# A change to a kernel

A Trainium2 kernel in raw Bass. Each change is traced through the code before it is run; then its result is given, and at the end why.

## The inputs

From the reference program:

~~~python
D_MODEL = 1024
BATCH = 1
SEQ = 1024
DEPTH = 1
N_HEADS_ATTN = 8
N_KV_HEADS = 2
GQA_GROUP = N_HEADS_ATTN // N_KV_HEADS
HEAD_DIM = 64
D_ATTN = N_HEADS_ATTN * HEAD_DIM
D_KV = N_KV_HEADS * HEAD_DIM
N_CONV_GROUPS = 8
D_CONV = D_MODEL - D_ATTN
CONV_WIDTH = 3
CMP_BLOCK = 32
CMP_STRIDE = 16
CMP_HIDDEN = 2 * HEAD_DIM
SEL_BLOCK = 64
SEL_TOPK = 16
WINDOW = 512
Q_CHUNK = 64
D_FF = 2816
FFN_CONV_WIDTH = 3
EPS = 1e-6
NEG = -1e30
BIG = 1e30
PROJ_WIDTHS = [D_ATTN] + [D_KV] * 6 + [3 * N_HEADS_ATTN] + [D_CONV] * 3
W_IN_COLS = sum(PROJ_WIDTHS)
kernel_name = "hymba_nsa_shortconv_convffn"
_drawn_inputs = setup_inputs
def setup_inputs(seed: int = 0) -> dict:
    key = jax.random.key(seed)
    ks = jax.random.split(key, 24)
    nrm = lambda k, shape, s: jax.random.normal(k, shape, jnp.float32) * s
    gain = lambda k, shape: 1.0 + 0.02 * jax.random.normal(k, shape, jnp.float32)
    L = DEPTH
    return {
        "x": nrm(ks[0], (BATCH, SEQ, D_MODEL), 1.0),
        "norm_mix_g": gain(ks[1], (L, D_MODEL)),
        "w_in": nrm(ks[2], (L, D_MODEL, W_IN_COLS), D_MODEL ** -0.5),
        "pos_ck": nrm(ks[3], (L, CMP_BLOCK, HEAD_DIM), 0.1),
        "w_ck1": nrm(ks[4], (L, CMP_BLOCK * HEAD_DIM, CMP_HIDDEN), (CMP_BLOCK * HEAD_DIM) ** -0.5),
        "w_ck2": nrm(ks[5], (L, CMP_HIDDEN, HEAD_DIM), CMP_HIDDEN ** -0.5),
        "pos_cv": nrm(ks[6], (L, CMP_BLOCK, HEAD_DIM), 0.1),
        "w_cv1": nrm(ks[7], (L, CMP_BLOCK * HEAD_DIM, CMP_HIDDEN), (CMP_BLOCK * HEAD_DIM) ** -0.5),
        "w_cv2": nrm(ks[8], (L, CMP_HIDDEN, HEAD_DIM), CMP_HIDDEN ** -0.5),
        "conv_mix_w": nrm(ks[9], (L, CONV_WIDTH, D_CONV), CONV_WIDTH ** -0.5),
        "norm_out_attn_g": gain(ks[10], (L, D_ATTN)),
        "norm_out_conv_g": gain(ks[11], (L, D_CONV)),
        "w_out": nrm(ks[12], (L, D_ATTN + D_CONV, D_MODEL), (D_ATTN + D_CONV) ** -0.5),
        "norm_ffn_g": gain(ks[13], (L, D_MODEL)),
        "w_gate": nrm(ks[14], (L, D_MODEL, D_FF), D_MODEL ** -0.5),
        "w_up": nrm(ks[15], (L, D_MODEL, D_FF), D_MODEL ** -0.5),
        "ffn_conv_w": nrm(ks[16], (L, FFN_CONV_WIDTH, D_FF), FFN_CONV_WIDTH ** -0.5),
        "ffn_conv_b": nrm(ks[17], (L, D_FF), 0.01),
        "w_down": nrm(ks[18], (L, D_FF, D_MODEL), D_FF ** -0.5),
        "norm_final_g": gain(ks[19], (D_MODEL,)),
    }
def setup_inputs(seed=0):
    import zlib
    import numpy as np
    out = dict(_drawn_inputs(seed))
    spreads = {}
    factors = {'pos_ck': 8.0,
     'norm_out_attn_g': 14.555,
     'norm_out_conv_g': 14.884,
     'norm_ffn_g': 4.824,
     'ffn_conv_b': 28.11,
     'norm_final_g': 8.034}
    for name, (base, spread) in spreads.items():
        noise = np.random.default_rng([zlib.crc32(name.encode()), seed]).standard_normal(out[name].shape)
        drawn = base * np.exp(spread * noise) if base else spread * noise
        out[name] = __import__('jax').numpy.asarray(drawn.astype(out[name].dtype))
    for name, factor in factors.items():
        out[name] = (out[name] * factor).astype(out[name].dtype)
    return out
~~~

## The kernel

This version passes the check below. Parts that the changes do not touch are left out, as marked.

~~~python
import numpy as np
import concourse.bass as bass
from concourse import mybir
from contextlib import ExitStack
F32 = mybir.dt.float32
F32R = mybir.dt.float32r
BF16 = mybir.dt.bfloat16
ALU = mybir.AluOpType
ACT = mybir.ActivationFunctionType
AX = mybir.AxisListType
P = 128
D = 1024
T = 1024
KT = D // P
TT = T // P
BANK = 512
HALVES = T // BANK
HEADS, KV, DH = 8, 2, 64
GROUP = HEADS // KV
DFF = 2816
FT = DFF // P
CMP_BLOCK, CMP_STRIDE = 32, 16
# ... lines 23 to 29 left out
EPS = 1e-6
# ... lines 31 to 39 left out
PAIRS = FT // 2
# ... lines 41 to 44 left out
P_GMIX, P_GOUT, P_GFFN, P_GFIN = 0, 8, 16, 24
# ... lines 46 to 57 left out
class Steps:
    def __init__(self, eng, sem):
        self.eng, self.sem, self.base, self.local, self.stack = eng, sem, 0, 0, []
    def add(self, ins):
# ... lines 62 to 73 left out
SEL, CMP, WIN = 0, 1, 2
# ... lines 75 to 101 left out
T_RING, T_BANK, O_BANK = 3, 4, 7
# ... lines 103 to 118 left out
FILL_PARTS, FILL_W = 4, T // 4
# ... lines 120 to 158 left out
def hybrid_layer(nc, xT, w_units, w_cmp1, w_cmp2, params_d, consts_d, masks_d, alibi_q, alibi_k, outT):
    with ExitStack() as ctx:
# ... lines 161 to 188 left out
        small = sb("small", [P, 56])
# ... lines 190 to 208 left out
        PS = ctx.enter_context(nc.psum_tensor("PS", [P, 8, BANK], F32))
        def par(c, n=1):
            return params[:, c:c + n] if isinstance(c, int) else params[:, bass.ds(c, n)]
# ... lines 212 to 221 left out
        KCMP, KSEL, KWIN, KEYS = 0, CW, CW + T, CW + 2 * T
# ... lines 223 to 315 left out
        x1_in, out_done = sem("x1_in"), sem("out_done")
# ... lines 317 to 320 left out
        ss_ready, ss_read, rt_ready, inv_rms_ready, rb_ready = (sem("ss_ready"), sem("ss_read"), sem("rt_ready"),
                                                             sem("inv_rms_ready"), sem("rb_ready"))
# ... lines 323 to 359 left out
        down_done, down_added = sem("down_done"), sem("down_added")
        x2sq_ready, acc2_ready, out_ready = sem("x2sq_ready"), sem("acc2_ready"), sem("out_ready")
        def at(base, coef, i, k):
            return (base + k) % RING, (base + k) // RING + (coef // RING) * i + 1, base + k + coef * i
        def norm_sums(acc, column=0, whole=True, bank=6):
# ... lines 365 to 378 left out
        def norm_dve(dve, steps, m, width, parts=1, bank=6):
# ... lines 380 to 386 left out
            nc.vector.tensor_scalar(small[:, 0:8], sums, 1.0 / width, EPS, ALU.mult, ALU.add).then_inc(ss_read, 1)
            dve.wait_ge(rt_ready, m + 1 + (m > 1))
            newton(steps).then_inc(inv_rms_ready, 1)
        def newton(steps, at=slice(0, 8)):
            v, root, r, rr, vrr, f, out = (small[:, c:c + 8][:, at] for c in (0, 8, 16, 32, 40, 48, 24))
            for ins in (lambda: nc.vector.reciprocal(r, root),
                        lambda: nc.vector.tensor_tensor(rr, r, r, ALU.mult),
                        lambda: nc.vector.tensor_tensor(vrr, rr, v, ALU.mult),
                        lambda: nc.vector.tensor_scalar(f, vrr, -0.5, 1.5, ALU.mult, ALU.add)):
                steps.add(ins())
                steps.settle()
            return nc.vector.tensor_tensor(out, f, r, ALU.mult)
# ... lines 399 to 402 left out
        def load(sp, base, coef, i, k):
            slot, held, n = at(base, coef, i, k)
            sp.wait_ge(unit_lo, n - RING + 1)
            src = w_units[n] if isinstance(n, int) else w_units[bass.ds(n, 1), :, :].rearrange("o p n -> (o p) n")
            cols = unit_cols(n)
            sp.dma_start(raw[:, slot, cols], src[:, cols]).then_inc(unit_in[slot], 16)
        def split_hi(act, base, coef, i, k, free=False):
# ... lines 410 to 413 left out
            cols = unit_cols(n)
            nc.scalar.activation(wh[:, slot, cols], raw[:, slot, cols], ACT.Copy).then_inc(unit_hi, 1)
        def split_lo(dve, base, coef, i, k, free=False):
# ... lines 417 to 420 left out
            cols = unit_cols(n)
            nc.vector.tensor_tensor(wl[:, slot, cols], raw[:, slot, cols], f32(wh[:, slot, cols]), ALU.subtract)\
                .then_inc(unit_lo, 1)
        def unit_tile(slot, p, hi, lo, kt, first, end):
            w_h, w_l = wh[:, slot, kt * P:(kt + 1) * P], wl[:, slot, kt * P:(kt + 1) * P]
            for h in range(HALVES):
                out, cols = PS[:, 2 * p + h, :], slice(h * BANK, (h + 1) * BANK)
                nc.tensor.matmul(out, w_h, hi(kt)[:, cols], start=first, stop=False)
                nc.tensor.matmul(out, w_h, lo(kt)[:, cols], start=False, stop=False)
            for h in range(HALVES):
                out, cols = PS[:, 2 * p + h, :], slice(h * BANK, (h + 1) * BANK)
# ... lines 432 to 450 left out
        ACC = F1[:, 4, :]
        SQ = [F1[:, 13, :], F1[:, 14, :]]
        LEFT, RIGHT = slice(0, BANK), slice(BANK, 2 * BANK)
        def half_of(h):
            return slice(h * BANK, (h + 1) * BANK)
        PRODUCTS = (("A11", "B11"), ("S2", "T2"), ("S1", "T1"), ("S3", "T3"), ("A12", "B21"), ("A22", "T4"), ("S4", "B22"))
        PRODUCT_BANK = (0, 1, 2, 1, 0, 3, 2)
        NP = len(PRODUCTS)
# ... lines 459 to 466 left out
        def operand(name, k, part):
# ... lines 468 to 476 left out
            return n(k + 4 * (name[1] == "2"))[:, RIGHT if name[2] == "2" else LEFT]
        def block_of(m, name):
            if name[0] == "S":
                return F1[:, X1 + 4 + int(name[1]) - 1, RIGHT]
# ... lines 481 to 483 left out
            return F1[:, X1 + 4 + b, LEFT] if m % 2 else raw[:, b // 2, half_of(b % 2)]
        def product_slot(w, n):
            s = (n + FIRST_SLOT) % SLOTS
            return w[:, s // 2, half_of(s % 2)]
        U3, U2 = raw[:, 2, LEFT], raw[:, 2, RIGHT]
        def folded(p, part):
            return 2 + 4 * (p - 1) + part
        DOWN = (("A11", "B11"), ("S1", "T1"), ("S2", "T2"), ("S4", "B22"), ("S3", "T3"), ("A12", "B21"), ("A22", "T4"))
        STEPS_DOWN = NP * PAIRS
        TAIL_K = 4
        HALF_D = KT // 2
        D1, D3 = F1[:, 4, LEFT], F1[:, 4, RIGHT]
        D2, D4 = PBm[:, 1024:1024 + BANK], PBm[:, 1024 + BANK:2048]
        def down_weight(w, v):
            return product_slot(w, NP * MATRICES + v)
        def down_raw(v):
            return raw[:, v % 4 // 2, half_of(v % 2)]
        def a_raw(n):
            return F1[:, X1 + 6 + n % 4 // 2, half_of(n % 2)]
        def a_part(n, part):
            s = n % 24
            return (R2[:, s, :] if s < 8 else R1[:, s - 8, :])[:, half_of(part)]
# ... lines 506 to 512 stand in the diff
        def final_add(n):
            return ADDS_OF_U2 + n + 1
        def square_slot(n):
            return SQ[n // 2 % 2][:, half_of(n % 2)]
        def acc2_count(n):
            h, k = divmod(n, KT)
            return sum(KT - 1 - s for s in TAIL_SUMS[:h]) + max(0, min(k, KT - 1 - TAIL_SUMS[h]))
        act_dram = nc.dram_tensor("gated", (NP, PAIRS, P, BANK), F32).ap()
        s_dram = nc.dram_tensor("weight_sums", (PAIRS, P, 4 * BANK), F32).ap()
# ... lines 522 to 528 left out
        def a_free(eng, n):
            if n < 8:
                eng.wait_ge(p_done, NP * (MATRICES - 1) + 3)
            elif n < 24:
# ... lines 533 to 535 left out
        def split_in_step(v):
            if v == 0:
                return [2, 3]
            if v == STEPS_DOWN - 5:
# ... lines 540 to 543 left out
        def _(sp):
# ... lines 545 to 567 left out
            for f in range(FILLS + 1):
                e, quarter = divmod(f, FILL_PARTS)
# ... lines 570 to 572 left out
                if f < FILLS:
                    if f > 1:
                        sp.wait_ge(fill_out, 16 * (f - 1))
                    sp.dma_start(fill_x[:, f % 2, :], xT[FILLED + e][:, fill_cols(quarter)]).then_inc(x_in[f % 2], 16)
                if f:
                    e, quarter = divmod(f - 1, FILL_PARTS)
                    sp.wait_ge(t_used, F_OF[f - 1] + 1)
                    sp.dma_start(part_dram[e][:, fill_cols(quarter)], fill_x[:, (f - 1) % 2, :]).then_inc(fill_out, 16)
# ... lines 581 to 595 left out
            def load_blocks(m, row):
                src = w_units[PAIR0 + 2 * m + row]
                if m == 1:
                    sp.dma_start(fill_blocks[:, 2 * row:2 * row + 2, :], src.rearrange("p (a b) -> p a b", a=2)).then_inc(blocks_in[1], 16)
# ... lines 600 to 602 left out
                else:
                    sp.dma_start(raw[:, row, :], src).then_inc(blocks_in[0], 16)
            def store_a(p, e, count):
                done = a_last if p == PAIRS - 1 else a_out
                sp.wait_ge(a_ready, count)
                if e:
                    sp.dma_start(act_dram[3][p], SA[1][:, LEFT]).then_inc(done, 16)
                    sp.dma_start(act_dram[5][p], SA[1][:, RIGHT]).then_inc(done, 16)
                else:
                    sp.dma_start(act_dram[0][p], SA[0][:, RIGHT]).then_inc(done, 16)
# ... lines 613 to 626 left out
            def load_down(v):
# ... lines 628 to 633 left out
                if name[0] == "S":
                    src = s_dram[k][:, (int(name[1]) - 1) * BANK:int(name[1]) * BANK]
                else:
                    src = w_units[DOWN0 + 2 * k + (name[2] == "2")][:, RIGHT if name[1] == "2" else LEFT]
                sp.dma_start(down_raw(v), src).then_inc(down_in[v % 4], 16)
            def load_a(n):
# ... lines 640 to 644 left out
                if n == 0:
                    sp.wait_ge(a_out, 48 * (PAIRS - 1))
                if n == PAIRS - 1:
                    sp.wait_ge(a_last, 48)
                if n == PAIRS:
                    sp.wait_ge(dt_out, 32 * (PAIRS - 1))
                if n == 2 * PAIRS - 1:
                    sp.wait_ge(dt_last, 32)
                sp.dma_start(a_raw(n), act_dram[q][k]).then_inc(a_in[n % 4], 16)
            sp.wait_ge(ws_out[0], 16 * ((PAIRS + 1) // 2))
            sp.wait_ge(ws_out[1], 16 * (PAIRS // 2))
# ... lines 656 to 659 left out
            for e in (1, 0):
                store_a(PAIRS - 1, e, folded(PAIRS - 1, 4 - e))
            for v in range(4, STEPS_DOWN):
                load_down(v)
                load_a(v)
                if 6 <= v < 6 + KT:
                    if v == 6:
                        sp.wait_ge(p_done, NP * MATRICES)
                        sp.wait_ge(a_last, 48)
                        sp.wait_ge(dt_made, 4 * PAIRS)
                    sp.dma_start(x2(v - 6), x1_dram[v - 6]).then_inc(x1_back, 16)
# ... lines 671 to 680 stand in the diff
            nc.gpsimd.memset(F1[:, ACCY, :], 0.0).then_inc(acc_clear, 1)
            pool.dma_start(masks[:, :], masks_d).then_inc(masks_in, 16)
            def load_weights(p):
                at = 4 * (p % 2)
                pool.dma_start(W2[:, at:at + 2, :], w_units[DOWN0 + 2 * p:DOWN0 + 2 * p + 2].rearrange("u p n -> p u n"))\
                    .then_inc(ws_in[p % 2], 16)
            def weight_sums(p):
                at = 4 * (p % 2)
                a11, a21, a12, a22 = (W2[:, at + n, cols] for n in (0, 1) for cols in (LEFT, RIGHT))
                s1, s2, s3, s4 = (W2[:, at + n, cols] for n in (2, 3) for cols in (LEFT, RIGHT))
# ... lines 691 to 693 left out
                nc.gpsimd.tensor_tensor(s1, a21, a22, ALU.add).then_inc(ws_made, 1)
# ... lines 695 to 701 left out
                if p + 2 < PAIRS:
# ... lines 703 to 708 left out
            for i in range(CONV_T):
                pool.wait_ge(conv_ready, i + 1)
                nc.gpsimd.tensor_tensor(F1[:, CT_S, :], F1[:, CT_S, :], F1[:, R_S, :], ALU.mult).then_inc(tapr_ready, 1)
# ... lines 712 to 714 left out
            pool.wait_ge(rb_ready, 2)
            for kv, c in ((0, P_POSK), (1, P_POSV)):
                nc.gpsimd.tensor_copy(RUNS[kv][:, :, :, CW], par(c, LEAD).rearrange("p (r o) -> p r o", o=1).broadcast_to([P, LEAD, KV])).then_inc(pos_in, 1)
                nc.gpsimd.tensor_copy(RUNS[kv][:, :, :, CW + 1:], par(c + LEAD, LEAD).rearrange("p (r o q) -> p r o q", o=1, q=1)
                                       .broadcast_to([P, LEAD, KV, 3])).then_inc(pos_in, 1)
            def query_tiles(g, half, h):
                tiles = slice(half * TT // 2, (half + 1) * TT // 2)
                return F1[0:DH, Q0 + 2 * g + h // 2, :].rearrange("p (i q) -> p i q", q=P)[:, tiles, :]
            def queries_again(g, half, h):
                src = query_tiles(g, half, h)
                nc.gpsimd.tensor_scalar(QB[half][0:DH, :, h, :], src, DH ** -0.5, None, ALU.mult).then_inc(qb_even, 1)
            def queries(g, half, h):
                src = query_tiles(g, half, h)
                if g:
                    pool.wait_ge(sc_ready, FREE_Q[1 + half])
                nc.gpsimd.tensor_scalar(QA[half][0:DH, :, h, :], src, DH ** -0.5, None, ALU.mult).then_inc(qp_hi, 1)
# ... lines 731 to 752 left out
            def gate_weights(n, which, h, count):
                g, i, _ = BLOCKS[n]
                part = lambda ap: ap.rearrange("p (b h) -> p b h", b=3)[:, which, h:h + count]
# ... lines 756 to 768 left out
            def weigh_compressed(n):
# ... lines 770 to 774 left out
                nc.gpsimd.tensor_tensor(e, e, weights(n, CMP, 0, GROUP).rearrange("p (h o) -> p h o", o=1)
                                        .broadcast_to([P, GROUP, CW]), ALU.mult).then_inc(ec_ready, 1)
# ... lines 777 to 784 left out
            nc.gpsimd.memset(ACC, 0.0).then_inc(acc_clear, 1)
# ... lines 786 to 798 left out
            def spread_silu(n, e):
                pool.wait_ge(silu_ready, n)
                nc.gpsimd.tensor_tensor(SA[e], SA[e], RB, ALU.mult).then_inc(sr_ready, 1)
            def sum_of(m, j):
# ... lines 803 to 810 left out
                if j == 1:
                    nc.gpsimd.tensor_tensor(a("S1"), a("A21"), a("A22"), ALU.add).then_inc(s_made, 1)
# ... lines 813 to 820 left out
            def act_sums(p):
# ... lines 822 to 824 left out
                nc.gpsimd.tensor_tensor(D1, SA[0][:, LEFT], SA[0][:, RIGHT], ALU.subtract).then_inc(dt_made, 1)
                nc.gpsimd.tensor_tensor(D3, SA[1][:, LEFT], SA[0][:, LEFT], ALU.subtract).then_inc(dt_made, 1)
                pool.wait_ge(dt_made, 4 * p + 1)
                nc.gpsimd.tensor_tensor(D2, SA[1][:, LEFT], D1, ALU.subtract).then_inc(dt_made, 1)
                pool.wait_ge(dt_made, 4 * p + 3)
                nc.gpsimd.tensor_tensor(D4, SA[1][:, RIGHT], D2, ALU.subtract).then_inc(dt_made, 1)
                pool.wait_ge(dt_made, 4 * p + 4)
                done = dt_last if p == PAIRS - 1 else dt_out
# ... lines 833 to 845 left out
                if m + 2 < MATRICES:
                    for j in range(1, 5):
                        sum_of(m + 2, j)
                spread_silu(m + 3, 1)
                spread_silu(m + 4, 0)
            act_sums(PAIRS - 1)
# ... lines 852 to 858 stand in the diff
                        nc.gpsimd.tensor_tensor(acc, square_slot(n - 1), square_slot(n), ALU.add).then_inc(acc2_ready, 1)
# ... lines 860 to 865 stand in the diff
                act.wait_ge(x_in[k], 16)
                nc.scalar.activation(h_hi(k), F1[:, k, :], ACT.Copy, scale=par(P_GMIX + k)).then_inc(g_hi, 1)
            def plain_square(k):
                if k > 2:
                    act.wait_ge(acc_ready, k - 2)
                dst = F1[:, 10, :] if k == 0 else F1[:, 8 + k % 2, :]
                nc.scalar.activation(dst, F1[:, k, :], ACT.Square).then_inc(sq_ready, 1)
# ... lines 873 to 882 left out
            act.wait_ge(rb_ready, 1)
            nc.scalar.activation(F1[:, R_S, :], pair(3), ACT.Copy).then_inc(r_ready, 1)
            nc.scalar.activation(F1[:, R2_S, :], pair(3), ACT.Square).then_inc(r_ready, 1)
            with act.Fori(0, CONV_T) as i:
                split_hi(act, 3, 3, i, 0)
                act.wait_ge(cu_ready, i + 1)
                nc.scalar.activation(F1[:, CT_S, :], F1[:, CU_S, :], ACT.Copy, scale=par(P_CONV + 3 * i + 2))\
# ... lines 890 to 892 left out
                nc.scalar.activation(F1[:, SQ_S, :], F1[:, bass.ds(Y0 + i, 1), :].rearrange("p o t -> p (o t)"),
                                     ACT.Square).then_inc(ysq_ready, 1)
# ... lines 895 to 897 left out
            act.wait_ge(ws_out[0], 16 * ((PAIRS + 1) // 2))
            act.wait_ge(ws_out[1], 16 * (PAIRS // 2))
# ... lines 900 to 921 left out
            def keys(g, half, part):
                rows, cols = slice(half * DH, (half + 1) * DH), slice(part * BANK, (part + 1) * BANK)
                nc.scalar.activation(KA[g][rows, KSEL + half * T:KSEL + (half + 1) * T][:, cols], F1[rows, K0 + 2 * g, cols],
                                     ACT.Copy).then_inc(k_hi, 1)
            def queries(g, half, h):
                tiles, rows = slice(half * TT // 2, (half + 1) * TT // 2), slice((h % 2) * DH, (h % 2 + 1) * DH)
                if g:
                    act.wait_ge(sc_ready, FREE_Q[1 + half])
                src = F1[rows, Q0 + 2 * g + h // 2, :].rearrange("p (i q) -> p i q", q=P)[:, tiles, :]
                nc.scalar.activation(QA[half][rows, :, h, :], src, ACT.Copy, scale=DH ** -0.5).then_inc(q_hi, 1)
                if h % 2:
                    nc.scalar.activation(QB[half][0:DH, :, h, :], src, ACT.Copy, scale=DH ** -0.5).then_inc(qb_odd, 1)
# ... lines 934 to 940 left out
            def values_hi(piece):
                act.wait_ge(vt_ready, 1)
                turned = pair(2).rearrange("p (j b d) -> p b j d", b=2, d=DH)
                for dst, b, tiles in VALUE_PIECES[piece]:
                    nc.scalar.activation(dst[:, :, 0:DH], turned[:, b, tiles, :], ACT.Copy).then_inc(v_hi, 1)
# ... lines 946 to 988 left out
            def split_step(s):
                n, br, j = STEPS[s]
                cols = turned_cols(br)
# ... lines 992 to 1049 left out
            def next_hi(d):
                nc.scalar.activation(n_hi(d), F1[:, X1 + d, :], ACT.Copy, scale=par(P_GFFN + d)).then_inc(n_hi_ready, 1)
            def residual_square(d):
# ... lines 1053 to 1055 left out
                nc.scalar.activation(SQ[0], F1[:, X1 + d, :], ACT.Square).then_inc(x1sq_ready, 1)
            def scaled(k):
                nc.scalar.activation(F1[:, X1 + k, :], F1[:, X1 + k, :], ACT.Copy, scale=par(P_GFFN + k)).then_inc(xg_ready, 1)
# ... lines 1059 to 1094 left out
            act.wait_ge(rb_ready, 3)
# ... lines 1096 to 1142 left out
            def a_split(n):
                act.wait_ge(a_in[n % 4], 16 * (n // 4 + 1))
                a_free(act, n)
                nc.scalar.activation(a_part(n, 0), a_raw(n), ACT.Copy).then_inc(da_hi, 1)
# ... lines 1147 to 1163 left out
            def squares(steps):
                for n in steps:
                    h, k = divmod(n, KT)
                    act.wait_ge(down_added, final_add(n))
                    if n > 3:
                        act.wait_ge(acc2_ready, acc2_count(max(n - 4, KT * ((n - 4) // KT) + 1)))
# ... lines 1170 to 1176 stand in the diff
                for n in split_in_step(v):
                    down_split(n)
                    a_split(n)
                if q == 4 and 4 <= k < 8:
                    squares([k - 4])
                if q == 5 and 1 <= k < 5:
                    squares([k + 3])
                if q == 6 and 1 <= k < 5:
# ... lines 1185 to 1192 stand in the diff
            def plain_lo(k):
                dve.wait_ge(g_hi, k + 1)
                nc.vector.scalar_tensor_tensor(h_lo(k), F1[:, k, :], par(P_GMIX + k), f32(h_hi(k)), ALU.mult, ALU.subtract)\
                    .then_inc(g_lo, 1)
            def plain_sum(k):
                dve.wait_ge(sq_ready, k + 1)
                if k > 1:
                    dve.wait_ge(acc_ready, k - 1)
                nc.vector.tensor_tensor(F1[:, 10, :], F1[:, 10, :], F1[:, 8 + k % 2, :], ALU.add).then_inc(acc_ready, 1)
            dve.wait_ge(params_in, 16)
            for k in range(KT):
# ... lines 1204 to 1206 left out
                elif k > RING:
# ... lines 1208 to 1211 left out
            norm_dve(dve, steps, 0, D)
            def evac(base, coef, i, k, slot):
                _, _, n = at(base, coef, i, k)
                dve.wait_ge(unit_done, n + 1)
                nc.vector.tensor_tensor(slot, pair((base + k) % 3), F1[:, R_S, :], ALU.mult).then_inc(qkv_ready, 1)
            dve.wait_ge(r_ready, 2)
            dve.wait_ge(acc_clear, 1)
            with dve.Fori(0, CONV_T) as i:
                steps.enter(i, CONV_T, 1)
# ... lines 1221 to 1223 left out
                nc.vector.tensor_tensor(F1[:, U_S, :], pair(0), F1[:, R2_S, :], ALU.mult).then_inc(u_ready, 1)
                dve.wait_ge(u_ready, i + 1)
                dve.wait_ge(unit_done, 3 * i + 2)
                nc.vector.tensor_tensor(cu, pair(1), F1[:, U_S, :], ALU.mult).then_inc(cu_ready, 1)
# ... lines 1228 to 1238 left out
                nc.vector.tensor_tensor(y, pair(2), tap, ALU.mult).then_inc(y_ready, 1)
                dve.wait_ge(ysq_ready, i + 1)
                nc.vector.tensor_tensor(F1[:, ACCY, :], F1[:, ACCY, :], F1[:, SQ_S, :], ALU.add).then_inc(accy_ready, 1)
# ... lines 1242 to 1246 left out
            dve.wait_ge(rb_ready, 2)
            for k in range(CONV_T):
                nc.vector.scalar_tensor_tensor(F1[:, Y0 + k, :], F1[:, Y0 + k, :], par(P_GOUT + 4 + k), pair(3),
                                               ALU.mult, ALU.mult).then_inc(yn_ready, 1)
# ... lines 1251 to 1265 left out
            def position_bias(kv):
# ... lines 1267 to 1269 left out
                nc.vector.tensor_tensor(hidc[:, kv, :, :], hidc[:, kv, :, :], HIDDEN[kv][:, 0], ALU.add).then_inc(posb_ready, 1)
            def gate_lo():
                slot, _, n = at(GATE_UNIT, 0, 0, 0)
                part = lambda ap, half: ap.rearrange("p (k c) -> p k c", c=P)[:, :, half * 3 * HEADS:(half + 1) * 3 * HEADS]
# ... lines 1274 to 1311 left out
            def keys(g, half, part):
                rows, other = slice(half * DH, (half + 1) * DH), slice((1 - half) * DH, (2 - half) * DH)
                cols = slice(KSEL + half * T + part * BANK, KSEL + half * T + (part + 1) * BANK)
# ... lines 1315 to 1318 left out
            def queries(g, half, h):
                tiles, e = slice(half * TT // 2, (half + 1) * TT // 2), h % 2
# ... lines 1321 to 1374 left out
            def over_compressed(n):
                _, i, _ = BLOCKS[n]
                cols = slice(CMP * GROUP, (CMP + 1) * GROUP)
# ... lines 1378 to 1387 left out
            def split_step(s):
                n, br, j = STEPS[s]
                cols = turned_cols(br)
# ... lines 1391 to 1458 left out
            def residual(d):
                split_lo(dve, OUT0 + d + 2, 0, 0, 0)
                dve.wait_ge(unit_done, OUT0 + d + 1)
                x1 = F1[:, X1 + d, :]
# ... lines 1463 to 1494 left out
            def taps(n, f, e, count):
# ... lines 1496 to 1501 left out
                nc.vector.scalar_tensor_tensor(T1[e][:, 2:], gate[:, 0:T - 2], par(P_FCW + 3 * f), T1[e][:, 2:],
                                               ALU.mult, ALU.add).then_inc(taps_ready, 1)
            def first_gate(e):
                dve.wait_ge(unit_done, FFN0 + 2 * e + 1)
                nc.vector.tensor_tensor(GR[e], pair(2 * e), RB, ALU.mult).then_inc(gr_ready, 1)
            def first_up(e):
                dve.wait_ge(unit_done, FFN0 + 2 * e + 2)
                dve.wait_ge(sr_ready, e + 1)
                nc.vector.tensor_tensor(SA[e], SA[e], pair(2 * e + 1), ALU.mult).then_inc(a_ready, 1)
# ... lines 1511 to 1526 left out
            def sum_u2(m):
                dve.wait_ge(p_done, NP * m + 2)
                dve.wait_ge(s1_made, m + 1)
                nc.vector.tensor_tensor(U2, PS[:, 4 * (m % 2) + 1, :], U3, ALU.add).then_inc(u2_made, 1)
            def sum_u3(m):
                dve.wait_ge(p_done, NP * m + 4)
                dve.wait_ge(u2_made, m + 1)
                nc.vector.tensor_tensor(U3, PS[:, 4 * (m % 2) + 1, :], U3, ALU.add).then_inc(u3_made, 1)
            def sum_c(m, quarter):
                e, at = quarter
                out = GR[e][:, at]
                if quarter == C22:
                    dve.wait_ge(u3_made, m + 1)
                    ins = nc.vector.tensor_tensor(out, PS[:, 4 * (m % 2) + 2, :], U3, ALU.add)
                elif quarter == C21:
                    dve.wait_ge(p_done, NP * m + 6)
                    ins = nc.vector.tensor_tensor(out, U3, PS[:, 4 * (m % 2) + 3, :], ALU.subtract)
                else:
                    dve.wait_ge(p_done, NP * m + 7)
                    ins = nc.vector.tensor_tensor(out, PS[:, 4 * (m % 2) + 2, :], U2, ALU.add)
                ins.then_inc(c_made, 1)
            def fold(m, quarter):
# ... lines 1549 to 1553 left out
                else:
                    dve.wait_ge(c_made, 3 * m + (C22, C21, C12).index(quarter) + 1)
                    made = GR[e][:, at]
                if m % 2 == 0:
                    nc.vector.tensor_tensor(GR[e][:, at], made, RB[:, at], ALU.mult).then_inc(gr_ready, 1)
                else:
                    dve.wait_ge(sr_ready, 2 * p + 2 - e)
                    nc.vector.tensor_tensor(SA[e][:, at], SA[e][:, at], made, ALU.mult).then_inc(a_ready, 1)
# ... lines 1562 to 1565 left out
            def a_split(n):
                dve.wait_ge(da_hi, n + 1)
                nc.vector.tensor_tensor(a_part(n, 1), a_raw(n), f32(a_part(n, 0)), ALU.subtract).then_inc(da_lo, 1)
# ... lines 1569 to 1599 left out
                            a_split(q // 2 - 2)
            sum_c(MATRICES - 1, C12)
            dve.wait_ge(c_made, 3 * MATRICES)
            fold(MATRICES - 1, C12)
            def add_down(bank, d, cols, before=0):
                if before:
# ... lines 1606 to 1621 stand in the diff
                for n in split_in_step(v):
                    down_split(n)
                    a_split(n)
                if v == PAIRS:
                    dve.wait_ge(x1_back, 16 * KT)
                if q and k == 0:
                    dve.wait_ge(dw_done, q * PAIRS)
                if q == 1 and k < 4:
                    add_down(k, k, RIGHT)
                if q == 2 and k < 8:
                    add_down(4 + k % 4, k, LEFT)
                if q == 3 and k < 4:
                    add_down(k, k, LEFT, before=ADDS_OF_P1 + k + 1)
                if q == 4 and k < 4:
                    add_down(4 + k, k, LEFT, before=ADDS_OF_P5 + k + 1)
                if q == 5 and k < 4:
                    add_down(k, 4 + k, LEFT, before=ADDS_OF_P1 + 4 + k + 1)
# ... lines 1639 to 1657 stand in the diff
                pe.wait_ge(unit_lo, n + 1)
                pe.wait_ge(g_lo, kt + 1)
                last = unit_tile(n, n, h_hi, h_lo, kt, kt == 0, kt == KT - 1)
                if kt == KT - 1:
                    last.then_inc(unit_done, 1)
            for n, kt in ((0, 0), (0, 1), (1, 0), (1, 1), (0, 2), (1, 2), (2, 0), (2, 1), (2, 2)):
# ... lines 1664 to 1685 left out
            def compressed_hidden(kv):
                pe.wait_ge(hc_lo, OF_SOURCE[kv])
                for l in range(CMP_BLOCK // 2):
                    late = l >= LEAD
                    s_both = source[:, :, :].rearrange("p a (r g m) -> p a r g m", g=KV, m=CMP_RUN)[:, :, l % LEAD, :, late:late + HW]
                    w_h, w_l, end = w1_hi[:, l, :], w1_lo[:, kv, l, :], l == CMP_BLOCK // 2 - 1
# ... lines 1692 to 1694 left out
            def gate_matmuls(n):
                pe.wait_ge(unit_lo, n + 1)
                for kt in range(KT):
                    w = wh[:, n % RING, kt * P:(kt + 1) * P]
                    for h in range(HALVES):
                        out, cols = PS[:, 2 * (n % 3) + h, :], half_of(h)
# ... lines 1701 to 1744 left out
            def scores(U):
# ... lines 1746 to 1766 left out
                def part(bank, col, key, count, masked):
# ... lines 1768 to 1860 left out
            def fill(f):
                e, quarter = divmod(f, FILL_PARTS)
# ... lines 1863 to 1868 left out
                out, cols = PS[:, T_BANK + at % T_RING, 0:FILL_W], slice(quarter * FILL_W, (quarter + 1) * FILL_W)
                for k in range(4):
                    w_h, w_l = (w[:, e % 2, k * P:(k + 1) * P] for w in (fill_hi, fill_lo))
# ... lines 1872 to 1928 left out
            def product(m, q):
# ... lines 1930 to 1937 left out
                elif q == 0:
                    pe.wait_ge(left, folded(m // 2, 2))
                elif q == 1:
                    pe.wait_ge(u3_made, m - 1)
                elif q == 2:
                    pe.wait_ge(c_made, 3 * (m - 1))
                elif q == 5:
# ... lines 1945 to 1947 left out
                elif q == 4:
                    pe.wait_ge(s1_made, m + 1)
                elif q == 6:
# ... lines 1951 to 1955 left out
                fresh = bank not in PRODUCT_BANK[:q]
                for k in range(4):
                    w_h, w_l = (product_slot(w, n)[:, k * P:(k + 1) * P] for w in (wh, wl))
                    nc.tensor.matmul(out, w_h, operand(name, k, 0), start=fresh and k == 0, stop=False, skip_group_check=not fresh)
                    nc.tensor.matmul(out, w_h, operand(name, k, 1), start=False, stop=False, skip_group_check=not fresh)
                    last = nc.tensor.matmul(out, w_l, operand(name, k, 0), start=False, stop=k == 3, skip_group_check=not fresh)
                last.then_inc(p_done, 1)
# ... lines 1963 to 1975 stand in the diff
                    pe.wait_ge(u3_made, MATRICES - 1)
                    pe.wait_ge(c_made, 3 * (MATRICES - 1))
                elif q == 1:
                    pe.wait_ge(a_ready, folded(PAIRS - 1, 2))
                    pe.wait_ge(u3_made, MATRICES)
                    pe.wait_ge(c_made, 3 * MATRICES)
# ... lines 1982 to 2004 stand in the diff
            for v in range(STEPS_DOWN - TAIL_K):
                if v % PAIRS == 0:
                    banks_free(v // PAIRS)
                pe.wait_ge(dw_lo, v + 1)
                pe.wait_ge(da_lo, v + 1)
                for d in range(HALF_D):
                    last = down_tile(v, d)
                last.then_inc(dw_done, 1)
                if v == SUMS_AT:
                    tail_sums(0)
                if v == SPREAD_AT:
# ... lines 2016 to 2027 stand in the diff
    q, kc, vc, ks, vs, kw, vw, gl, bg, cg, u = _OFF[:-1]
    out = []
    for j in range(CONV_T):
        out += [range(o + j * P, o + (j + 1) * P) for o in (u, cg, bg)]
    out += [range(q + j * P, q + (j + 1) * P) for j in range(4)]
# ... lines 2033 to 2072 left out
    both = np.zeros((KV, KV, AR, CW + 2 * T), np.float32)
    for g in range(KV):
        both[g, g] = ak
    return consts, m, aq.reshape(KV * AR, GROUP * T), both.reshape(KV, KV * AR, CW + 2 * T)
def kernel(x, norm_mix_g, w_in, pos_ck, w_ck1, w_ck2, pos_cv, w_cv1, w_cv2, conv_mix_w, norm_out_attn_g,
# ... lines 2078 to 2091 left out
    cols = lambda a, n: np.asarray(a).reshape(n, P).T
# ... lines 2093 to 2107 left out
    args.append(nc.dram_tensor("outT", (KT, P, T), F32, kind="ExternalOutput").ap())
# ... lines 2109 to 2111 left out
~~~

## The check

Each version is built for the chip and then run in the instruction-level simulator with its race detector on. The run must end, and the outputs must be finite and agree with the reference within bounds. A version can fail by a data race, a semaphore race, a deadlock, NaN or inf, wrong values, a read of memory that it has not written, or a refusal by the build. The simulator fills memory that was never written with NaN and refuses most reads of bytes that still belong to an earlier tile.

## Change 1, to the kernel above

~~~diff
--- before.py
+++ after.py
@@ -506,7 +506,21 @@
         def x2(k):
             return F1[:, X1 + k if k < 4 else k - 4, :]
         TAIL_SUMS = (0, 1)
-        SUMS_BANK, SPREAD_BANK = (4, 6), (5, 7)
+        SUMS_BANK, SPREAD_BANK = (4, 6, 4), (5, 7, 5)
+        QUARTERS, QUARTER = 2, BANK // 2
+        TAIL_PARTS = 1 + QUARTERS
+        def quarter(c):
+            return slice(c * QUARTER, (c + 1) * QUARTER)
+        def tail_cols(part):
+            return slice(BANK + (part - 1) * QUARTER, BANK + part * QUARTER) if part else LEFT
+        def tail_tiles(part):
+            return slice(4 + 2 * (part - 1), 4 + 2 * part) if part else slice(0, 4)
+        def quarter_square(c, d):
+            return KT + HALF_D + HALF_D * c + d
+        def quarter_add(c, d):
+            return ADDS_OF_P2 + HALF_D * c + d + 1
+        def quarter_acc(c, d):
+            return KT - 1 + HALF_D - 1 + (HALF_D - 1) * c + d + 1
         LAST_Q = PAIRS * (NP - 1)
         SUMS_AT, NORM_AT, SPREAD_AT, SCALE_AT = LAST_Q + 1, LAST_Q + 2, LAST_Q + 4, LAST_Q + 5
         ADDS_OF_P1, ADDS_OF_P5, ADDS_OF_U2, ADDS_OF_P3, ADDS_OF_U3, ADDS_OF_P2 = 4, 12, 16, 20, 24, 28
@@ -671,10 +685,11 @@
             for k in range(KT):
                 sp.wait_ge(out_ready, k + 1)
                 sp.dma_start(outT[k][:, LEFT], x2(k)[:, LEFT]).then_inc(out_done, 16)
-            for k in range(KT):
-                sp.wait_ge(out_ready, KT + k + 1)
-                sp.dma_start(outT[k][:, RIGHT], x2(k)[:, RIGHT]).then_inc(out_done, 16)
-            sp.wait_ge(out_done, 16 * HALVES * KT)
+            for part in range(1, TAIL_PARTS):
+                for k in range(KT):
+                    sp.wait_ge(out_ready, KT * part + k + 1)
+                    sp.dma_start(outT[k][:, tail_cols(part)], x2(k)[:, tail_cols(part)]).then_inc(out_done, 16)
+            sp.wait_ge(out_done, 16 * TAIL_PARTS * KT)
         @block.gpsimd
         def _(pool):
             pool.wait_ge(ss_ready, 1)
@@ -852,7 +867,7 @@
             pool.wait_ge(dt_last, 32)
             for h in range(HALVES):
                 acc = ACC[:, half_of(h)]
-                for k in range(1, KT - TAIL_SUMS[h]):
+                for k in range(1, HALF_D if h else KT):
                     n = KT * h + k
                     pool.wait_ge(x2sq_ready, n + 1)
                     if k == 1:
@@ -860,6 +875,13 @@
                     else:
                         pool.wait_ge(acc2_ready, acc2_count(n - 1))
                         nc.gpsimd.tensor_tensor(acc, acc, square_slot(n), ALU.add).then_inc(acc2_ready, 1)
+            for c in range(QUARTERS):
+                acc = ACC[:, tail_cols(1 + c)]
+                for d in range(HALF_D - 1):
+                    n = quarter_square(c, d)
+                    pool.wait_ge(x2sq_ready, n + 1)
+                    pool.wait_ge(acc2_ready, quarter_acc(c, d) - 1)
+                    nc.gpsimd.tensor_tensor(acc, acc, square_slot(n)[:, 0:QUARTER], ALU.add).then_inc(acc2_ready, 1)
         @block.scalar
         def _(act):
             def plain_hi(k):
@@ -1170,7 +1192,7 @@
                     nc.scalar.activation(square_slot(n), x2(k)[:, half_of(h)], ACT.Square).then_inc(x2sq_ready, 1)
             def tail_root(h):
                 act.wait_ge(ss_read, 5 + h)
-                at = slice(4 * h, 4 * h + 4)
+                at = tail_tiles(h)
                 nc.scalar.activation(small[:, 8:16][:, at], small[:, 0:8][:, at], ACT.Sqrt).then_inc(rt_ready, 1)
             for v in range(STEPS_DOWN):
                 q, k = divmod(v, PAIRS)
@@ -1185,8 +1207,23 @@
                     squares([KT + k - 1])
                 if v == NORM_AT:
                     tail_root(0)
-            squares(range(KT + HALF_D, 2 * KT))
+            def squares_of_quarter(c, tiles):
+                for d in tiles:
+                    n = quarter_square(c, d)
+                    act.wait_ge(down_added, quarter_add(c, d))
+                    if c and d == HALF_D - 1:
+                        act.wait_ge(ss_ready, 5)
+                    elif c:
+                        act.wait_ge(acc2_ready, quarter_acc(0, d))
+                    else:
+                        act.wait_ge(acc2_ready, acc2_count(max(n - 4, KT + 1)))
+                    nc.scalar.activation(square_slot(n)[:, 0:QUARTER], x2(HALF_D + d)[:, tail_cols(1 + c)], ACT.Square)\
+                        .then_inc(x2sq_ready, 1)
+            squares_of_quarter(0, range(HALF_D))
+            squares_of_quarter(1, range(2))
             tail_root(1)
+            squares_of_quarter(1, range(2, HALF_D))
+            tail_root(2)
         @block.vector
         def _(dve):
             steps = Steps(dve, dve_step)
@@ -1606,16 +1643,18 @@
                     dve.wait_ge(down_added, before)
                 x1 = x2(d)[:, cols]
                 nc.vector.tensor_tensor(x1, PS[:, bank, :], x1, ALU.add).then_inc(down_added, 1)
+            def tail_mean(h):
+                at = tail_tiles(h)
+                dve.wait_ge(ss_ready, 4 + h)
+                nc.vector.tensor_scalar(small[:, 0:8][:, at], PS[:, SUMS_BANK[h], 0:at.stop - at.start], 1.0 / D, EPS,
+                                        ALU.mult, ALU.add).then_inc(ss_read, 1)
             def tail_norm(h):
-                at = slice(4 * h, 4 * h + 4)
-                dve.wait_ge(ss_ready, 4 + h)
-                nc.vector.tensor_scalar(small[:, 0:8][:, at], PS[:, SUMS_BANK[h], 0:4], 1.0 / D, EPS, ALU.mult, ALU.add)\
-                    .then_inc(ss_read, 1)
                 dve.wait_ge(rt_ready, 5 + h)
-                newton(steps, at).then_inc(inv_rms_ready, 1)
+                newton(steps, tail_tiles(h)).then_inc(inv_rms_ready, 1)
             def tail_scale(h, k):
-                x1 = x2(k)[:, half_of(h)]
-                nc.vector.scalar_tensor_tensor(x1, x1, par(P_GFIN + k), PS[:, SPREAD_BANK[h], :], ALU.mult, ALU.mult)\
+                x1, cols = x2(k)[:, tail_cols(h)], tail_cols(h)
+                nc.vector.scalar_tensor_tensor(x1, x1, par(P_GFIN + k), PS[:, SPREAD_BANK[h], 0:cols.stop - cols.start],
+                                               ALU.mult, ALU.mult)\
                     .then_inc(out_ready, 1)
             for v in range(STEPS_DOWN):
                 q, k = divmod(v, PAIRS)
@@ -1639,19 +1678,36 @@
                 if q == 6 and k < 4:
                     add_down(4 + k, k, RIGHT, before=k + 1)
                 if v == NORM_AT:
+                    tail_mean(0)
                     tail_norm(0)
                 if v == SCALE_AT:
                     dve.wait_ge(rb_ready, 4)
                 if SCALE_AT <= v < SCALE_AT + 4:
                     tail_scale(0, 2 * (v - SCALE_AT))
                     tail_scale(0, 2 * (v - SCALE_AT) + 1)
+            def add_quarter(c, d):
+                dve.wait_ge(down_done, HALF_D * c + d + 1)
+                x1 = x2(HALF_D + d)[:, tail_cols(1 + c)]
+                nc.vector.tensor_tensor(x1, PS[:, d, quarter(c)], x1, ALU.add).then_inc(down_added, 1)
             for d in range(HALF_D):
-                dve.wait_ge(down_done, d + 1)
-                add_down(d, HALF_D + d, RIGHT)
+                add_quarter(0, d)
+            add_quarter(1, 0)
+            add_quarter(1, 1)
+            tail_mean(1)
+            add_quarter(1, 2)
             tail_norm(1)
+            add_quarter(1, 3)
             dve.wait_ge(rb_ready, 5)
+            for k in range(3):
+                tail_scale(1, k)
+            tail_mean(2)
+            tail_scale(1, 3)
+            tail_norm(2)
+            for k in range(4, KT):
+                tail_scale(1, k)
+            dve.wait_ge(rb_ready, 6)
             for k in range(KT):
-                tail_scale(1, k)
+                tail_scale(2, k)
         @block.tensor
         def _(pe):
             def plain_unit(n, kt):
@@ -1963,13 +2019,14 @@
             for m in range(MATRICES):
                 for q in range(NP):
                     product(m, q)
-            def down_tile(v, d):
+            def down_tile(v, d, cols=slice(0, BANK)):
                 q, k = divmod(v, PAIRS)
                 w_h, w_l = (down_weight(w, v)[:, d * P:(d + 1) * P] for w in (wh, wl))
-                out, fresh = PS[:, 4 * (q % 2) + d, :], q == 0 or q % 2 == 1
-                nc.tensor.matmul(out, w_h, a_part(v, 0), start=fresh and k == 0, stop=False, skip_group_check=not fresh)
-                nc.tensor.matmul(out, w_h, a_part(v, 1), start=False, stop=False, skip_group_check=not fresh)
-                return nc.tensor.matmul(out, w_l, a_part(v, 0), start=False, stop=k == PAIRS - 1, skip_group_check=not fresh)
+                out, fresh = PS[:, 4 * (q % 2) + d, cols], q == 0 or q % 2 == 1
+                a_h, a_l = (a_part(v, part)[:, cols] for part in range(2))
+                nc.tensor.matmul(out, w_h, a_h, start=fresh and k == 0, stop=False, skip_group_check=not fresh)
+                nc.tensor.matmul(out, w_h, a_l, start=False, stop=False, skip_group_check=not fresh)
+                return nc.tensor.matmul(out, w_l, a_h, start=False, stop=k == PAIRS - 1, skip_group_check=not fresh)
             def banks_free(q):
                 if q == 0:
                     pe.wait_ge(gr_ready, folded(PAIRS - 1, 2))
@@ -1982,23 +2039,26 @@
                 else:
                     pe.wait_ge(down_added, (ADDS_OF_P1, ADDS_OF_P5, ADDS_OF_U2, ADDS_OF_P3, ADDS_OF_U3)[q - 2])
             def tail_sums(h):
-                last_square = KT * (h + 1) - 1
-                pe.wait_ge(acc2_ready, acc2_count(last_square))
+                tiles = tail_tiles(h).stop - tail_tiles(h).start
+                pe.wait_ge(acc2_ready, quarter_acc(h - 1, HALF_D - 2) if h else acc2_count(KT - 1))
                 pe.wait_ge(down_added, ADDS_OF_U3 + SUMS_BANK[h] - 4 + 1)
-                for part in range(1 + TAIL_SUMS[h]):
+                n = quarter_square(h - 1, HALF_D - 1)
+                for part in range(2 if h else 1):
                     if part:
-                        n = last_square - TAIL_SUMS[h] + part
                         pe.wait_ge(x2sq_ready, n + 1)
-                    for t in range(TT // HALVES):
-                        src = square_slot(n)[:, t * P:(t + 1) * P] if part else ACC[:, half_of(h)][:, t * P:(t + 1) * P]
+                    for t in range(tiles):
+                        src = (square_slot(n) if part else ACC[:, tail_cols(h)])[:, t * P:(t + 1) * P]
                         last = nc.tensor.matmul(PS[:, SUMS_BANK[h], t:t + 1], src, ones[:, 0:1], start=part == 0 and t == 0,
-                                                stop=part == TAIL_SUMS[h] and t == 3)
+                                                stop=part == (1 if h else 0) and t == tiles - 1)
                 last.then_inc(ss_ready, 1)
             def tail_spread(h):
+                at = tail_tiles(h)
                 pe.wait_ge(inv_rms_ready, 3 + h + 1)
                 pe.wait_ge(down_added, ADDS_OF_U3 + SPREAD_BANK[h] - 4 + 1)
-                for t in range(TT // HALVES):
-                    column = 24 + h * TT // HALVES + t
+                if h == 2:
+                    pe.wait_ge(out_ready, KT)
+                for t in range(at.stop - at.start):
+                    column = 24 + at.start + t
                     last = nc.tensor.transpose(PS[:, SPREAD_BANK[h], t * P:(t + 1) * P],
                                                small[:, column:column + 1].broadcast_to([P, P]), ident)
                 last.then_inc(rb_ready, 1)
@@ -2016,12 +2076,16 @@
                     tail_spread(0)
             pe.wait_ge(dw_lo, STEPS_DOWN)
             pe.wait_ge(da_lo, STEPS_DOWN)
-            for d in range(HALF_D):
-                for v in range(STEPS_DOWN - TAIL_K, STEPS_DOWN):
-                    last = down_tile(v, d)
-                last.then_inc(down_done, 1)
-            tail_sums(1)
+            for c in range(QUARTERS):
+                for d in range(HALF_D):
+                    for v in range(STEPS_DOWN - TAIL_K, STEPS_DOWN):
+                        last = down_tile(v, d, quarter(c))
+                    last.then_inc(down_done, 1)
+                    if c == 1 and d == 1:
+                        tail_sums(1)
             tail_spread(1)
+            tail_sums(2)
+            tail_spread(2)
 _W = [512] + [128] * 6 + [24] + [512] * 3
 _OFF = [int(v) for v in np.cumsum([0] + _W)]
 def _unit_columns():
~~~

### Trace

1. The hunks in order.
 - Constants: `SUMS_BANK` (4,6,4), `SPREAD_BANK` (5,7,5), QUARTER = 256, and index helpers.
 - SP: stores the right half in two quarters, final `out_done` 384.
 - Pool: the second half stops at k = 3, then six 256-column adds into ACC.
 - ACT: root slices from `tail_tiles`, eight 256-column squares, three roots.
 - DVE: `tail_mean` split from `tail_norm`, eight `add_quarter`, three scale passes.
 - PE: `down_tile` takes columns, the last four steps run per quarter on banks 0 to 3, and sums and spreads run three times.

2. Counts of `down_added`. The loop adds 4 + 8 + 4 + 4 + 4 + 4 = 28, which equals `ADDS_OF_P2`. The DVE order is (0,0) to (0,3) = 29 to 32, then (1,0) to (1,3) = 33 to 36. `quarter_add(c, d)` = 28 + 4c + d + 1 gives 29, 32, 33 and 36 at the corners. The moves of `tail_mean(1)` and `tail_norm(1)` between adds do not alter that order. This agrees.

3. Counts of `acc2_ready`. Half 0 makes 7 and half 1 (k = 1 to 3) makes 3, so 10 stand before the quarters. `quarter_acc(c, d)` = 11 + 3c + d gives 11, 12, 13, then 14, 15, 16. Pool waits for `quarter_acc - 1`: 10 on the first trip, 13 for (1,0), 15 on the last. Each is the preceding Pool add, so ACC is not read stale.

4. Could a square overwrite a slot still in use? `quarter_square` gives n = 12 to 19, slot n % 4.
 - n = 12 waits for `acc2_count(9)` = 8, the add that reads squares 8 and 9. n = 13 waits for 8, n = 14 for 9, n = 15 for 10; each is the add that read the old slot.
 - n = 16, 17, 18 wait for 11, 12, 13, the readers of 12, 13, 14.
 - n = 19 reuses slot 3, whose square 15 PE reads in `tail_sums(1)`. It waits for `ss_ready` 5, which that call posts.
 ACT issues n = 0 to 19 in order, so every `x2sq_ready` wait of n + 1 names its own square.

5. Shared norm semaphores. The three earlier norms leave `inv_rms_ready` at 3, and the tails wait for 4, 5, 6. The tail waits are `ss_ready` 4, 5, 6; `ss_read` 5, 6, 7; `rt_ready` 5, 6, 7; `rb_ready` 4, 5, 6. The first of each series is unchanged and each tail posts once.

6. Is there a circle among PE, Pool, ACT and DVE?
 - PE posts `down_done` 1 to 4, then 5 and 6, then enters `tail_sums(1)`, needing acc2 13 and x2sq 16. Those need only adds 29 to 32.
 - DVE performs (1,0) and (1,1), and `tail_mean(1)` takes ss 5. `add_quarter(1, 2)` takes `down_done` 7, which PE makes after the sums.
 - `tail_root(1)` stands after squares 16 and 17, needing adds 33 and 34, already issued. `tail_norm(1)` can finish, followed by (1,3).
 - PE then spreads part 1 with inv 5. `tail_sums(2)` needs acc2 16 and x2sq 20, whose sources need adds 35 and 36, both before the `rb_ready` 5 wait on DVE.
 - `tail_mean(2)` takes ss 6, ACT takes `ss_read` 7, DVE takes rt 7, PE takes inv 6, DVE takes rb 6.
 The chain ends.

7. PSUM contents. In the last four steps q = 6 and k = 7 to 10, so `fresh` is False and no start clears a bit. Columns 0:256 and 256:512 each receive all four v, with three products each. Both quarters keep accumulating onto the sums already there; the Trainium skill's PSUM page says a matmul without the first flag adds where the bit is set. `tail_sums(1)` starts bank 6 once at part 0, t = 0, while the down sums are in banks 0 to 3, so that clear cannot touch them.

8. Reused banks 4 and 5. `tail_sums(2)` rewrites bank 4, read earlier by `tail_mean(0)`; PE passed `inv_rms_ready` 4 in `tail_spread(0)`, and DVE posts that after the mean. `tail_spread(2)` rewrites bank 5 after `pe.wait_ge(out_ready, KT)`, the eighth scale of part 0. Banks 6 and 7 wait for `down_added` 27 and 28, their last loop adds.

9. Banks 0 to 3 are now read in quarter 0 while quarter 1 is written. Does something order them? DVE reads `PS[:, d, quarter(0)]` after `down_done` d + 1. PE writes `PS[:, d, quarter(1)]` later. For d = 2 and 3, `tail_sums(1)` stands between and waits for work that needs add 32, so these are ordered. For d = 0 and 1 PE has no wait after the quarter-0 reads. The byte ranges are 0:1024 against 1024:2048 of the 2 KiB bank, so the bytes are disjoint. The skill's PSUM page says simultaneous access by two engines to one bank and quadrant is a collision even with disjoint columns, and advises guarding by bank. On time: after `down_done` 1, PE runs 36 matmuls of 256 columns in other banks before it returns to bank 0, at least 3.8 µs at 2.4 GHz. PE began only after `dw_lo` and `da_lo` reached 77, the last DVE splits, so DVE is free to read 256 columns at once. The same 36-matmul distance holds for bank 1. No overlap in time follows, though no semaphore excludes one.

10. Data reads. `tail_scale(1, k)` rewrites x2 columns 512:768 in place. It follows rt 6, which ACT posts after squares 12 to 17, so its square reads and the adds 29 to 32 are behind it. Part 2 follows rt 7, after squares 18 and 19 and add 36. Newton works on two columns, 4:6 then 6:8, and the transposes read columns 28, 29 and 30, 31. The roots write 12:14 and 14:16. Each is written before its read.

11. Stores and shapes. `out_ready` runs 1 to 8, 9 to 16, 17 to 24 with k rising in each pass; SP waits for 8·part + k + 1. Three passes of eight DMAs give 384. Matmul outputs are 256 columns inside one bank, and Pool touches only SBUF.

12. Weighing. Counts, slot reuse and the engine chain all close. The riskiest new access is PE's quarter-1 write to banks 0 and 1 against DVE's quarter-0 read. Its bytes are disjoint and 36 matmuls separate it, but only a bank-level order check would object. The forecast is a pass, with that bank conflict as the leading alternative.

Verdict before the run: it passes the check (chance of passing: 66 in 100).

### Result

The version failed with a data race.

~~~text
PsumBankConflict: PSUM bank conflict (core 0): PE WRITE(PS) and the earlier DVE READ(PS) both use PSUM bank 0, partitions 0-31, and nothing orders them: the earlier instruction is DVE instruction #1266 and engine PE is only synchronized with DVE instructions through #1259.
Prior Instruction I-6722 : DVE TensorTensor wait:S[down_done]>=1 out=[dt.float32@F1_set+512:[[15360, 128], [1, 256]]] in=[dt.float32@PS_set:[[4096, 128], [1, 256]], dt.float32@F1_set+512:[[15360, 128], [1, 256]]] op=AluOpType.add  update:S[down_added]++1
Current Instruction I-13905 :  PE Matmult out=[dt.float32@PS_set+256:[[4096, 128], [1, 256]]] in=[dt.float32r@R2_set+1280:[[8192, 128], [1, 256]], dt.float32r@wh_set+512:[[3072, 128], [1, 128]]] start_tensor_calc=False stop_tensor_calc=False tile_size=(128, 128) tile_position=(0, 0) 
~~~

## Trying a fix

Step 9 found it: bank 0, DVE #1266 is `add_quarter(0, 0)`, count 29 of `down_added`, and PE's `quarter(1)` write at `PS_set+256` has no wait for it. Bank 1 has the same gap. Each bank needs its own add awaited; distance in matmuls orders nothing.

~~~diff
--- before.py
+++ after.py
@@ -2079,4 +2079,6 @@
             for c in range(QUARTERS):
                 for d in range(HALF_D):
+                    if c:
+                        pe.wait_ge(down_added, quarter_add(c - 1, d))
                     for v in range(STEPS_DOWN - TAIL_K, STEPS_DOWN):
                         last = down_tile(v, d, quarter(c))
~~~

Before PE writes the second quarter of bank d it now waits for `down_added` 29 + d, the add that read the first quarter there. Those adds need only `down_done` 1 to 4, already posted, so no circle arises. Banks 4 to 7 have waits of their own in `tail_sums` and `tail_spread`. What remains is a fault that the first error hid, in the later sums, roots or stores; their counts close when recounted. Chance of passing: 88 in 100.

The patched version passed the check.

The run confirms that the wait on `quarter_add(0, d)` removes the conflict and that no second fault was hidden; the patched version was not run on a chip. It cures the fault and keeps the quarter split, giving up only PE's freedom to re-enter bank 0 or 1 before the add. "Each bank needs its own add awaited" is too broad: banks 2 and 3 were already ordered through `tail_sums(1)`, so their waits add nothing.

## Why change 1 failed

The deciding rule is on the Trainium skill's PSUM page: accesses by two engines must be guarded by bank and quadrant, even where their columns are disjoint. Before the change PE wrote each of these banks in one pass and never returned to it after `down_done`, so DVE's read needed no wait behind it.

A chip could be harmed: the page says simultaneous access raises `PSUM_COLLISION` and corrupts reads. Whether these two overlap on a chip is not run, but no semaphore excludes it.

The trace in hindsight. Step 9 found the pair and the rule, then dismissed it: "No overlap in time follows, though no semaphore excludes one." A distance of 36 matmuls is not an order. Step 12 then set aside "only a bank-level order check", although the check runs with a race detector and lists a data race as a failure.

The timing claim was also unsound. "So DVE is free" ignores `tail_scale(0, …)`, which runs for `v` = 71 to 74. The printed test `v == STEPS_DOWN - 5` is `v` = 72, so the last splits likely precede six scales; six instructions also lie between #1259 and #1266. At the Vector page's 120 + 512 cycles each, they take about 3.95 µs, against 3.84 µs for the 36 matmuls. PE also spends 12 matmuls, 1.28 µs, on bank 0 before it posts `down_done` 1, so it returns about 5.1 µs after the splits if it starts as soon as they end, while the six scales and the 256-column read end at about 4.3 µs. By these estimates the margin may be under 1 µs, and it orders nothing. The counts in steps 2, 3 and 5 hold.

To carry over. When a change splits a PSUM output into column parts and TensorE returns to the same bank and quadrant after another engine may have started reading the first part, require semaphores that order the return after that read. A wait on the read itself does this, and so does a chain through a wait that TensorE already makes, as `tail_sums(1)` does for banks 2 and 3. Disjoint columns and an estimated time gap do not replace that order.
